# A change to a kernel

A Trainium2 kernel in raw Bass. Each change is traced through the code before it is run; then its result is given, and at the end why.

## The inputs

From the reference program:

~~~python
D_MODEL = 2048
BATCH = 1
SEQ = 256
DEPTH = 1
NSA_HEADS = 16
NSA_GROUPS = 4
NSA_HEADS_PER_GROUP = NSA_HEADS // NSA_GROUPS
NSA_HEAD_DIM = 64
NSA_ROPE_DIM = NSA_HEAD_DIM // 4
CMP_BLOCK = 32
CMP_STRIDE = 16
CMP_HIDDEN = 256
SEL_BLOCK = 64
SEL_TOPK = 16
WINDOW = 512
N_NSA_BRANCHES = 3
MLA_HEADS = 16
MLA_Q_RANK = 512
MLA_KV_RANK = 256
MLA_NOPE_DIM = 64
MLA_ROPE_DIM = 32
MLA_V_DIM = 64
PEER_HEADS = 8
PEER_N_KEYS = 128
PEER_N_EXPERTS = PEER_N_KEYS * PEER_N_KEYS
PEER_QUERY_DIM = 256
PEER_TOPK = 16
PEER_TOKEN_BLOCK = 128
N_BRANCHES = 2
ROPE_THETA = 500000.0
NORM_EPS = 1e-6
Q_BLOCK = 128
SEL_Q_BLOCK = 32
NEG_INF = -1e30
FORCE_BONUS = 1e4
IN_SIZES = (NSA_HEADS * NSA_HEAD_DIM,
            N_NSA_BRANCHES * 2 * NSA_GROUPS * NSA_HEAD_DIM,
            N_NSA_BRANCHES * NSA_HEADS,
            MLA_Q_RANK,
            MLA_KV_RANK,
            MLA_ROPE_DIM,
            N_BRANCHES * D_MODEL)
IN_COLS = sum(IN_SIZES)
~~~

The reference program's inputs, by name, type and shape:

~~~text
x: float32 [1, 256, 2048]
c: float32 [1, 2048]
positions: int32 [1, 256]
ada_w: float32 [1, 2048, 12288]
ada_b: float32 [1, 12288]
attn_pre_g: float32 [1, 2048]
attn_post_g: float32 [1, 2048]
w_in: float32 [1, 2048, 7504]
cmp_pe: float32 [1, 2, 32, 64]
cmp_w1: float32 [1, 2, 2048, 256]
cmp_b1: float32 [1, 2, 256]
cmp_w2: float32 [1, 2, 256, 64]
mla_q_norm_g: float32 [1, 512]
mla_w_q_up: float32 [1, 512, 1536]
mla_kv_norm_g: float32 [1, 256]
mla_w_kv_up: float32 [1, 256, 2048]
w_branch_nsa: float32 [1, 1024, 2048]
w_branch_mla: float32 [1, 1024, 2048]
w_out: float32 [1, 2048, 2048]
ffn_pre_g: float32 [1, 2048]
ffn_post_g: float32 [1, 2048]
peer_w_q: float32 [1, 2048, 2048]
peer_sub_keys: float32 [1, 8, 2, 128, 128]
peer_u: float32 [1, 16384, 2048]
peer_v: float32 [1, 16384, 2048]
~~~

## The kernel

This version passes the check below. Parts that the changes do not touch are left out, as marked.

~~~python
from contextlib import ExitStack
import numpy as np
import concourse.bass as bass
from concourse import mybir
ALU = mybir.AluOpType
ACT = mybir.ActivationFunctionType
AX_X = mybir.AxisListType.X
F32 = mybir.dt.float32
I32 = mybir.dt.int32
U32 = mybir.dt.uint32
P = 128
D = 2048
SEQ = 256
NT = SEQ // P
KD = D // P
NC = 512
HEADS, GROUPS, HD = 16, 4, 64
RPG = HEADS // GROUPS
NROPE, MROPE = 16, 32
CB, CS, CH = 32, 16, 256
NCMP = (SEQ - CB) // CS + 1
MQ, MKV, MN = 512, 256, 64
MD = MN + MROPE
# ... lines 24 to 30 left out
EPS = 1e-6
NEG = -1e30
NSA_SCALE = HD ** -0.5
MLA_SCALE = MD ** -0.5
PH, NK, TOPK = 8, 128, 16
RING = 8
BATCH = 4
WSLOTS = 8
ADA_SLOTS = 4
NSEG = 6
TWO_PI = 2.0 * np.pi
PI_PARTS = (6.28125, 0.0019340515136718750, 1.2556659146e-06)
MAGIC = 12582912.0
PI_CLAMP = 3.1415925
class Chain:
    def __init__(self, eng, sem):
        self.eng, self.sem, self.n, self.i, self.step = eng, sem, 0, None, 0
    def did(self, ins):
        ins.then_inc(self.sem, 1)
        self.n += 1
        return ins
    def wait(self):
        self.eng.wait_ge(self.sem, self.n if self.i is None else self.i * self.step + self.n)
    def link(self, ins):
        self.did(ins)
        self.wait()
    def enter(self, i, step):
        self.i, self.step, self.n0 = i, step, self.n
    def leave(self, times):
        assert self.n - self.n0 == self.step, (self.n - self.n0, self.step)
        self.n, self.i = self.n0 + times * self.step, None
def build(nc, x, c, positions, ada_w, ada_b, attn_pre_g, attn_post_g, w_in, cmp_pe, cmp_w1, cmp_b1, cmp_w2,
          mla_q_norm_g, mla_w_q_up, mla_kv_norm_g, mla_w_kv_up, w_branch_nsa, w_branch_mla, w_out,
          ffn_pre_g, ffn_post_g, peer_w_q, peer_sub_keys, peer_u, peer_v, out):
    mod_dram = nc.dram_tensor("mod_rows", [4, D], F32).ap()
# ... lines 66 to 68 left out
    def rows(w):
        return w.rearrange("l (j p) n -> p (l j) n", p=P)
# ... lines 71 to 75 left out
    with ExitStack() as ctx:
        def sem(name):
            return ctx.enter_context(nc.semaphore(name))
        KW = 256
        XR, WR, PR, GR, TR, AR, RR = 16, 32, 27, 32, 16, 36, 24
        WORK = 17
        total = XR + WR + PR + GR + TR + AR + RR + WORK
        arena = ctx.enter_context(nc.sbuf_tensor("arena", [P, total * KW], F32))
# ... lines 84 to 91 left out
        def at(off, *dims):
            n = int(np.prod(dims))
            v = arena[:, off:off + n]
            names = ["a", "b", "c", "d", "e"][:len(dims)]
            if len(dims) > 1:
                v = v.rearrange("p (" + " ".join(names) + ") -> p " + " ".join(names), **dict(zip(names, dims)))
            return v
        X = at(o_x, NT, D)
# ... lines 100 to 154 left out
        scores = at(o_a, NT, PH, 2 * NK)
        yacc = at(o_a + 16 * KW, D)
        gate_f_row = at(o_a + 24 * KW, D)
        sst = at(o_a + 32 * KW, 2, NK)
        stmp = at(o_a + 33 * KW, 2 * NK)
        cand = at(o_a + 32 * KW, TOPK, TOPK)
        onehot = at(o_a + 34 * KW, 2, TOPK, TOPK)
        diag = [at(o, P) for o in [o_p + 24 * KW + P * i for i in range(6)] + [o_k + 16 * KW + P * i for i in range(2)]]
# ... lines 163 to 165 left out
        Urow = [at(o, D) for o in slot_off[:RING]]
        Vrow = [at(o, D) for o in slot_off[RING:2 * RING]]
        def sb(name, shape, dt=F32):
            return ctx.enter_context(nc.sbuf_tensor(name, shape, dt))
        ident = sb("ident", [P, P])
        ones = sb("ones", [P, P])
        causal = sb("causal", [P, 2 * P])
        blocks = sb("blocks", [P, RPG])
        cmask = sb("cmask", [P, NT, NCMP])
        cmask01 = sb("cmask01", [P, NT, NCMP])
        sincos = sb("sincos", [P, 2, NT, 16])
        ang = sb("ang", [P, 3, NT * 16])
        freq = sb("freq", [P, 16])
# ... lines 179 to 182 left out
        msq = sb("msq", [P, 16])
# ... lines 184 to 196 left out
        top = sb("top", [P, 3, TOPK])
        topi = sb("topi", [P, 3, TOPK], U32)
        topf = sb("topf", [P, 2, TOPK])
        ab_u = sb("ab_u", [P, 2, TOPK], U32)
        ab_f = sb("ab_f", [P, 2, TOPK])
        i12 = sb("i12", [P, 2, TOPK])
        iota_i = sb("iota_i", [P, TOPK], I32)
        iota_f = sb("iota_f", [P, TOPK])
        exp_f = sb("exp_f", [P, TOPK])
        idx_next = sb("idx_next", [P, TOPK], U32)
        idx_now = sb("idx_now", [P, 2, TOPK], U32)
        gate_e = sb("gate_e", [P, TOPK])
        gate_s = sb("gate_s", [P, 4])
        gate_next = sb("gate_next", [P, TOPK])
# ... lines 211 to 214 left out
        PS = ctx.enter_context(nc.psum_tensor("PS", [P, 8, 512], F32))
        dve_done, act_done, pool_done = sem("dve_done"), sem("act_done"), sem("pool_done")
        dve_passed, pool_passed = sem("dve_passed"), sem("pool_passed")
# ... lines 218 to 223 left out
        msq_ready, root_ready = sem("msq_ready"), sem("root_ready")
# ... lines 225 to 243 left out
        grp_ready, grp_free = sem("grp_ready"), sem("grp_free")
# ... lines 245 to 248 left out
        q_out, sc_in, sc_out = sem("q_out"), sem("sc_in"), sem("sc_out")
        sst_ready, top_ready, gexp_ready, idx_ready, idx_taken = (sem("sst_ready"), sem("top_ready"), sem("gexp_ready"),
                                                                  sem("idx_ready"), sem("idx_taken"))
        u_in = [sem(f"u_in{i}") for i in range(RING)]
        v_in = [sem(f"v_in{i}") for i in range(RING)]
        u_free, v_free = sem("u_free"), sem("v_free")
        gelu_ready, coef_ready, diag_ready, y_free = sem("gelu_ready"), sem("coef_ready"), sem("diag_ready"), sem("y_free")
        out_ready, out_stored = sem("out_ready"), sem("out_stored")
        CH_MAIN, CH_TAIL, CH_GATE = 6, 1, 8
        CH_QUP, CH_KVUP = HEADS * MD // NC, HEADS * 2 * MN // NC
        TAIL = GM0 - CH_MAIN * NC
        N_QUP = CH_MAIN + CH_TAIL + CH_GATE
        N_KVUP = N_QUP + CH_QUP
        N_OUT = N_KVUP + CH_KVUP
        W_TAIL = CH_MAIN * 8
        W_GATE = W_TAIL + 8
        W_CMP = W_GATE + CH_GATE * 8
        W_QUP = W_CMP + 8
        W_KVUP = W_QUP + CH_QUP * 2
        W_BR = W_KVUP + CH_KVUP
        W_OUT = W_BR + 4 * 8
        W_PQ = W_OUT + 4 * 8
        TB_H, TB_CMP, TB_LAT, TB_O, TB_M, TB_SK, TB_H2 = 8, 1, 3, 8, 8, 4, 8
        NB_CMP = TB_H
        NB_LAT = NB_CMP + TB_CMP
        NB_O = NB_LAT + TB_LAT
        NB_M = NB_O + TB_O
        NB_SK = NB_M + TB_M
        NB_H2 = NB_SK + TB_SK
        NSA_UNITS = GROUPS * RPG * 2
        MLA_BODY = 8
        RMS_X, RMS_LAT, RMS_Y, RMS_X1, RMS_F = 0, 2, 6, 8, 10
        def banks_out(eng, n):
            eng.wait_ge(tr_out[0], (n + 1) // 2)
            if n // 2:
                eng.wait_ge(tr_out[1], n // 2)
        def oT_place(n):
            return 4 * (n // 2), n % 2
        def h_place(n):
            return 4 * (n % 4), n // 4
        block = ctx.enter_context(nc.Block())
        @block.sync
        def _(sp):
            for t in range(NT):
                sp.dma_start(X[:, t, :], x_v[:, t, :]).then_inc(x_in, 16)
            def load(m, src, cols=NC, first=False, i=None, step=0):
                if not first:
                    need = m - WSLOTS + 1
                    sp.wait_ge(w_used, need if i is None else i * step + need)
                sp.dma_start(wring[:, m % WSLOTS, :, 0:cols], src).then_inc(w_landed[m % WSLOTS], 16)
            for k in range(8):
                load(k, win_v[:, 2 * k:2 * k + 2, 0:NC], first=True)
            with sp.Fori(0, CH_MAIN - 1) as i:
                for k in range(8):
                    load(8 + k, win_v[:, 2 * k:2 * k + 2, bass.ds(i * NC + NC, NC)], i=i, step=8)
            for k in range(8):
                load(W_TAIL + k, win_v[:, 2 * k:2 * k + 2, CH_MAIN * NC:GM0], cols=TAIL)
            with sp.Fori(0, CH_GATE) as i:
                for k in range(8):
                    load(W_GATE + k, win_v[:, 2 * k:2 * k + 2, bass.ds(i * NC + GM0, NC)], i=i, step=8)
            for k in range(8):
                sp.wait_ge(w_used, W_CMP + k - WSLOTS + 1)
                sp.dma_start(w1ring[:, (W_CMP + k) % WSLOTS, :, :],
                             w1_v[:, k // 4, 4 * (k % 4):4 * (k % 4) + 4, :]).then_inc(w_landed[(W_CMP + k) % WSLOTS], 16)
            for n in range(CH_QUP):
                for k in range(2):
                    load(W_QUP + 2 * n + k, qup_v[:, 2 * k:2 * k + 2, n * NC:(n + 1) * NC])
            for n in range(CH_KVUP):
                load(W_KVUP + n, kvup_v[:, 0:2, n * NC:(n + 1) * NC])
            sp.wait_ge(mod_stored, 16 * 5)
            sp.wait_ge(o_free, 2 + NSA_UNITS + HEADS)
            sp.wait_ge(grp_free, 1 + GROUPS + HEADS // MLA_BODY)
            for dst, row, seg, gain in ((gate_a_row, 0, 2, attn_post_g), (shift_f_row, 1, 3, None),
                                        (scale_f_row, 2, 4, ffn_pre_g)):
                if row:
                    sp.wait_ge(row_used, row)
                sp.dma_start(dst, mod_dram[row, :].partition_broadcast(P)).then_inc(row_in, 16)
                sp.dma_start(bias_tmp, ada_b[0, seg * D:(seg + 1) * D].partition_broadcast(P)).then_inc(row_in, 16)
                if gain is not None:
                    sp.dma_start(gain_tmp, gain[0, :].partition_broadcast(P)).then_inc(row_in, 16)
            with sp.Fori(0, 4) as i:
                for k in range(8):
                    w_v = wn_v if k < 4 else wm_v
                    kk = 2 * (k % 4)
                    load(W_BR + k, w_v[:, kk:kk + 2, bass.ds(i * NC, NC)], i=i, step=8)
            for w0, w_v in ((W_OUT, wo_v), (W_PQ, wpq_v)):
                with sp.Fori(0, 4) as i:
                    for k in range(8):
                        load(w0 + k, w_v[:, 2 * k:2 * k + 2, bass.ds(i * NC, NC)], i=i, step=8)
                if w0 == W_OUT:
                    banks_out(sp, NB_M + TB_M)
                    sk_v = peer_sub_keys.rearrange("l h s n d -> (l h s) n d")
                    for k in range(2 * PH):
                        sp.dma_start(sk_raw[:, k, :], sk_v[k]).then_inc(sk_in, 16)
            sp.wait_ge(h2_ready, NT)
            sp.dma_start(gate_f_row, mod_dram[3, :].partition_broadcast(P)).then_inc(row_in, 16)
            sp.dma_start(bias_tmp, ada_b[0, 5 * D:6 * D].partition_broadcast(P)).then_inc(row_in, 16)
            sp.dma_start(yacc, ffn_post_g[0, :].partition_broadcast(P)).then_inc(row_in, 16)
            for t in range(NT):
                sp.wait_ge(out_ready, t + 1)
                sp.dma_start(out_v[:, t, :], X[:, t, :]).then_inc(out_stored, 16)
            sp.wait_ge(out_stored, 16 * NT)
# ... lines 351 to 353 left out
            def ada(j, seg, i=None):
                n = seg * KD + j
                if i is None:
                    src = ada_v[:, j, seg * D:(seg + 1) * D]
                    if n >= ADA_SLOTS:
                        pool.wait_ge(ada_used, n - ADA_SLOTS + 1)
                else:
                    src = ada_v[:, j, bass.ds(i * D + seg * D, D)]
                    pool.wait_ge(ada_used, i * KD + (n - ADA_SLOTS + 1))
                pool.dma_start(ada_ring[:, j % ADA_SLOTS, :], src).then_inc(ada_in[j % ADA_SLOTS], 16)
# ... lines 364 to 432 left out
            def unit(u, now):
                pool.wait_ge(idx_ready, u + 1)
                pool.sem_inc(pool_passed, 1)
                pool.tensor_copy(idx_now[:, now, :], idx_next[:, :]).then_inc(idx_taken, 1)
                pool.wait_ge(idx_taken, u + 2)
                pool.sem_inc(pool_passed, 1)
                for b in range(TOPK // BATCH):
                    for tab, ring, free, landed in ((u_tab, Urow, u_free, u_in), (v_tab, Vrow, v_free, v_in)):
                        pool.wait_ge(free, u * TOPK + (b + 1) * BATCH)
                        pool.sem_inc(pool_passed, 1)
                        for e in range(b * BATCH, (b + 1) * BATCH):
                            pool.indirect_dma_start(
                                ring[e % RING], None, tab,
                                bass.IndirectOffsetOnAxis(ap=idx_now[:, now, e:e + 1], axis=0)).then_inc(landed[e % RING], 16)
# ... lines 447 to 452 left out
        def _(act):
# ... lines 454 to 472 left out
            def root(n, col, cnt):
                act.wait_ge(msq_ready, n)
                nc.scalar.activation(rstd[:, col:col + cnt], msq[:, col:col + cnt], ACT.Sqrt).then_inc(root_ready, 1)
            def bank_out(n, dst, upto=4 * P):
                act.wait_ge(tr_done, n + 1)
                src = PS[:, 4 + n % 4, 0:upto]
                if len(dst.shape) == 3:
                    src = src.rearrange("p (a b) -> p a b", b=P)
                nc.scalar.copy(dst, src).then_inc(tr_out[0], 1)
# ... lines 482 to 484 left out
            def chunk_out(n, m_end, dst, func=ACT.Copy, i=None, step=0, tiles=0):
                act.wait_ge(w_used, m_end if i is None else i * (step * tiles) + m_end)
                for t in range(NT):
                    d = dst(t)
                    ins = nc.scalar.activation(d, PS[:, (n % 2) * 2 + t, 0:d.shape[-1]], func)
                ins.then_inc(pj_out, 1)
            def mod_out(r, i):
                act.wait_ge(ada_cols, i * 2 + (r + 3))
                act.wait_ge(mod_stored, i * 32 + 16 * (r + 1))
                nc.scalar.copy(mod_row[0:1, :].rearrange("p (a b) -> p a b", a=4), PS[0:1, 4:8, :]).then_inc(mod_ready, 1)
                act.wait_ge(mod_ready, i * 2 + (r + 2))
                act.dma_start(mod_dram[bass.ds(i * 2 + r, 1), :], mod_row[0:1, :]).then_inc(mod_stored, 16)
            with act.Fori(0, CH_MAIN // 2) as i:
                for k in range(2):
# ... lines 499 to 509 left out
            act.wait_ge(tr_done, NB_CMP + 1)
            nc.scalar.copy(cmp_cols[:, :], PS[:, 4 + NB_CMP % 4, 0:36]).then_inc(tr_out[0], 1)
            root(2, RMS_LAT, 4)
            bank_out(NB_LAT + 1, cqT[:, :, P:2 * P])
# ... lines 514 to 528 left out
            def softmax_exp(n, i, step, scale):
                ring = n % 2
                act.wait_ge(prob_in, i * step + (n + 1))
                for t in range(NT):
                    lo, hi = (0, P) if t == 0 else (P, 3 * P)
                    ins = nc.scalar.activation(s_prob[:, ring, lo:hi], s_prob[:, ring, lo:hi], ACT.Exp,
                                               bias=nmax[:, ring, t:t + 1], scale=scale,
                                               accum_out=ssum[:, n % 4, t:t + 1])
                ins.then_inc(prob_ready, 1)
            def probs_out(n, i, step):
                act.wait_ge(o_in, i * step + (n + 1))
                act.wait_ge(pt_in, i * step + (n + 3))
                nc.scalar.copy(probT[:, n % 2, :], PS[:, 2 + n % 2, 0:384]).then_inc(pt_ready, 1)
            U = 2 * RPG
            with act.Fori(0, GROUPS) as g:
                act.wait_ge(heads_in, g * 2 + 1)
                nc.scalar.copy(qT.rearrange("p a t b -> p (a t b)"), PS[:, 6, :]).then_inc(qT_ready, 1)
                act.wait_ge(cexp_in, g + 1)
                nc.scalar.activation(csc[:, :, :], csc[:, :, :], ACT.Exp, scale=NSA_SCALE).then_inc(cexp_ready, 1)
# ... lines 548 to 582 left out
            for n in range(8):
                act.wait_ge(sc_in, n + 1)
                nc.scalar.copy(scores[:, n // 4, 2 * (n % 4):2 * (n % 4) + 2, :],
                               PS[:, n, :].rearrange("p (h n) -> p h n", h=2)).then_inc(sc_out, 1)
            act.wait_ge(sc_out, 8)
            scores_v = scores.rearrange("p t h n -> p (t h) n")
            def fetch(u, src):
                nc.scalar.copy(sst.rearrange("p s n -> p (s n)"), src).then_inc(sst_ready, 1)
                act.wait_ge(top_ready, u + 1)
                nc.scalar.activation(gate_e[:, :], top[:, 2, :], ACT.Exp, bias=gate_s[:, 0:1],
                                     accum_out=gate_s[:, 1:2]).then_inc(gexp_ready, 1)
            def unit(u, last=False):
                if not last:
                    act.wait_ge(idx_ready, u + 1)
                    fetch(u + 1, scores_v[:, bass.ds(u + 1, 1), :].rearrange("p a n -> p (a n)"))
                for b in range(TOPK // BATCH):
                    cols = slice(b * BATCH, (b + 1) * BATCH)
                    act.wait_ge(u_free, u * TOPK + (RING + (b + 1) * BATCH))
                    nc.scalar.activation(act_g[:, cols], dots[:, cols], ACT.Gelu_apprx_tanh).then_inc(gelu_ready, 1)
                    act.wait_ge(v_free, u * TOPK + (b + 1) * BATCH)
                    act.wait_ge(coef_ready, u * 4 + (b + 1))
                    for e in range(b * BATCH, (b + 1) * BATCH):
                        nc.scalar.activation(diag[e % 8], ident[:, :], ACT.Copy,
                                             scale=coef[:, e:e + 1]).then_inc(diag_ready, 1)
            fetch(0, scores_v[:, 0, :])
            with act.Fori(0, PH) as u:
                unit(u)
            root(5, RMS_F, 1)
            with act.Fori(0, PH - 1) as u:
                unit(u + PH)
            unit(2 * PH - 1, True)
            root(6, RMS_F + 1, 1)
        @block.tensor
        def _(pe):
            def tile_ready(m, i=None, uses=0):
                v = 16 * (m // WSLOTS + 1)
                pe.wait_ge(w_landed[m % WSLOTS], v if i is None else i * (16 * uses) + v)
            def transposes(n, srcs):
                if n >= 4:
                    pe.wait_ge(tr_out[n % 2], n // 2 - 1)
                for k, s in enumerate(srcs):
                    r = s.shape[0]
                    ins = nc.tensor.transpose(PS[0:s.shape[1], 4 + n % 4, k * P:k * P + r], s, ident[0:r, 0:r])
                ins.then_inc(tr_done, 1)
            def column_sums(acc, m):
                for k in range(4):
                    ins = nc.tensor.matmul(PS[0:m, 4 + k, :], ones[:, 0:m], acc[:, k * NC:(k + 1) * NC],
                                           start=True, stop=True)
                ins.then_inc(ada_cols, 1)
            def chunk(n, m, lhs, ktiles, cols=NC, i=None, step=0):
                if i is not None:
                    pe.wait_ge(pj_out, i * step + (n - 1))
# ... lines 635 to 714 left out
            def score(n, i, step, q, k):
                pe.wait_ge(s_free, i * step + (n + 1))
                nc.tensor.matmul(PS[:, n % 2, 0:P], q(0), k(0, P), start=True, stop=True)
                nc.tensor.matmul(PS[:, n % 2, P:3 * P], q(1), k(0, 2 * P), start=True, stop=True).then_inc(s_in, 1)
            def turn(n, i, step):
                pe.wait_ge(prob_ready, i * step + (n + 1))
                pe.wait_ge(pt_ready, i * step + (n + 1))
                for k in range(3):
                    ins = nc.tensor.transpose(PS[:, 2 + n % 2, k * P:(k + 1) * P], s_prob[:, n % 2, k * P:(k + 1) * P],
                                              ident[:, :])
                ins.then_inc(pt_in, 1)
            def weigh(n, i, step, v):
                pe.wait_ge(pt_ready, i * step + (n + 3))
                pe.wait_ge(o_free, i * step + (n + 1))
                nc.tensor.matmul(PS[:, 4 + n % 2, 0:HD], probT[:, n % 2, 0:P], v(0), start=True, stop=True)
                nc.tensor.matmul(PS[:, 4 + n % 2, HD:2 * HD], probT[:, n % 2, P:2 * P], v(0), start=True, stop=False)
                nc.tensor.matmul(PS[:, 4 + n % 2, HD:2 * HD], probT[:, n % 2, 2 * P:3 * P], v(1),
                                 start=False, stop=True).then_inc(o_in, 1)
            pe.wait_ge(pj_out, 2 + N_OUT)
            U = 2 * RPG
# ... lines 735 to 776 left out
            M = MLA_BODY
            with pe.Fori(0, HEADS // M) as i:
                def turn_heads(r):
                    pe.wait_ge(m_staged, i * (3 * M) + 3 * (r + 1))
                    pe.wait_ge(mt_ready, i * M + (r + 1))
                    for k in range(4):
                        ins = nc.tensor.transpose(PS[0:MD, 6 + r % 2, k * P:(k + 1) * P], mst[:, r % 2, k // 2, k % 2, :],
                                                  ident[:, :])
                    ins.then_inc(mt_in, 1)
                turn_heads(0)
                for n in range(M + 2):
# ... lines 788 to 795 left out
                    if n >= 2:
                        weigh(NSA_UNITS + n - 2, i, M, lambda kt: kvm[:, kt, bass.ds(
                            i * (M * 2 * MN) + (n - 2) * 2 * MN + MN, MN)])
            pe.wait_ge(grp_free, 1 + GROUPS + HEADS // M)
            pe.wait_ge(o_free, 2 + NSA_UNITS + HEADS)
            for n in range(TB_O):
# ... lines 802 to 824 left out
            with pe.Fori(0, 2) as i:
                for k in range(2):
                    chunk(2 + N_OUT + k, W_OUT + 8 * k, mergedT, KD, i=i, step=2)
            pe.wait_ge(sk_in, 16 * 2 * PH)
            for n in range(TB_SK):
                transposes(NB_SK + n, [sk_raw[:, 4 * n + k, :] for k in range(4)])
# ... lines 831 to 852 left out
                for k in range(4):
                    hp = 4 * (n % 4) + k
                    ins = nc.tensor.matmul(PS[:, n, k * NK:(k + 1) * NK], qryT[:, hp, t * P:(t + 1) * P], skT[:, hp, :],
                                           start=True, stop=True)
                ins.then_inc(sc_in, 1)
            pe.wait_ge(sc_out, 8)
            def unit(u):
                pe.wait_ge(y_free, u + 1)
                for e in range(TOPK):
                    pe.wait_ge(v_in[e % RING], u * 32 + 16 * (e // RING + 1))
                    pe.wait_ge(diag_ready, u * TOPK + (e + 1))
                    for k in range(4):
                        ins = nc.tensor.matmul(PS[:, k, :], diag[e % 8], Vrow[e % RING][:, k * NC:(k + 1) * NC],
                                               start=(e == 0), stop=(e == TOPK - 1))
                    ins.then_inc(v_free, 1)
            with pe.Fori(0, 2 * PH) as u:
                unit(u)
        @block.vector
        def _(dve):
            v = nc.vector
            ch = Chain(dve, dve_done)
            link = ch.link
            for k, (s, n) in enumerate(((s_free, 2), (pt_in, 2), (o_in, 2), (o_free, 2), (pt_ready, 2), (mt_in, 2),
                                        (mt_ready, 2), (br_out, 2), (q_out, 2), (u_free, RING), (v_free, RING),
                                        (pj_out, 2), (mod_stored, 16), (mod_ready, 1))):
                v.memset(msq[:, k:k + 1], 0.0).then_inc(s, n)
            for k, s in enumerate((grp_free, idx_taken, y_free)):
                v.memset(rstd[:, k:k + 1], 0.0).then_inc(s, 1)
            def reduced(r, k):
                link(v.tensor_scalar(ang[:, 2, :], ang[:, k, :], 1.0 / TWO_PI, None, ALU.mult))
                link(v.tensor_scalar(ang[:, 2, :], ang[:, 2, :], MAGIC, None, ALU.add))
                link(v.tensor_scalar(ang[:, 2, :], ang[:, 2, :], MAGIC, None, ALU.subtract))
                for part in PI_PARTS:
                    link(v.scalar_tensor_tensor(out=ang[:, r, :], in0=ang[:, 2, :], scalar=-part, in1=ang[:, r, :],
                                                op0=ALU.mult, op1=ALU.add))
# ... lines 888 to 900 left out
            v.tensor_scalar(ang[:, 0:2, :], ang[:, 0:2, :], PI_CLAMP, -PI_CLAMP, ALU.min, ALU.max).then_inc(angle_ready, 1)
            def mean_square(col, src, junk):
                return v.tensor_tensor_reduce(junk, src, src, 1.0 / src.shape[-1], EPS, ALU.mult, ALU.add,
                                              msq[:, col:col + 1])
            def inverse_root(n, col, cnt):
                dve.wait_ge(root_ready, n)
                link(v.reciprocal(rstd[:, col:col + cnt], rstd[:, col:col + cnt]))
            dve.wait_ge(x_in, 16 * NT)
            ch.wait()
            for t in range(NT):
                ins = mean_square(RMS_X + t, X[:, t, :], h_tok[:, t, :])
            ins.then_inc(msq_ready, 1)
            inverse_root(1, RMS_X, NT)
            dve.wait_ge(silu_ready, 1)
            def segment(acc, uses, seg, i=None):
                for j in range(KD):
                    k = 16 * (uses + j // ADA_SLOTS + 1)
                    dve.wait_ge(ada_in[j % ADA_SLOTS], k if i is None else i * (16 * 2 * KD // ADA_SLOTS) + k)
                    w = ada_ring[:, j % ADA_SLOTS, :]
                    if j:
                        dve.wait_ge(ada_used, seg * KD + j if i is None else i * (2 * KD) + (seg * KD + j))
                        ins = v.scalar_tensor_tensor(out=acc, in0=w, scalar=csil[:, j:j + 1], in1=acc,
                                                     op0=ALU.mult, op1=ALU.add)
                    else:
                        ins = v.tensor_scalar(acc, w, csil[:, 0:1], None, ALU.mult)
                    ins.then_inc(ada_used, 1)
            segment(ada_acc[0], 0, 0)
            dve.wait_ge(ada_cols, 1)
            v.tensor_tensor(shift_row.rearrange("p (a b) -> p a b", a=4), shift_row.rearrange("p (a b) -> p a b", a=4),
                            PS[:, 4:8, :], ALU.add).then_inc(ada_taken, 1)
            segment(ada_acc[0], 4, 1)
            dve.wait_ge(ada_cols, 2)
            v.tensor_tensor(scale_row.rearrange("p (a b) -> p a b", a=4), scale_row.rearrange("p (a b) -> p a b", a=4),
                            PS[:, 4:8, :], ALU.add).then_inc(ada_taken, 1)
            dve.wait_ge(ada_taken, 2)
            link(v.scalar_tensor_tensor(out=scale_row, in0=scale_row, scalar=1.0, in1=gain_row, op0=ALU.add, op1=ALU.mult))
            def modulate(dst, src, col, scale, shift, ready):
                for t in range(NT):
                    link(v.scalar_tensor_tensor(out=dst[:, t, :], in0=src[:, t, :], scalar=rstd[:, col + t:col + t + 1],
                                                in1=scale, op0=ALU.mult, op1=ALU.mult))
                    v.tensor_tensor(dst[:, t, :], dst[:, t, :], shift, ALU.add).then_inc(ready, 1)
            modulate(h_tok, X, RMS_X, scale_row, shift_row, htok_ready)
            def bank_out(n, dst):
                dve.wait_ge(tr_done, n + 1)
                v.tensor_copy(dst, PS[:, 4 + n % 4, :].rearrange("p (a b) -> p a b", b=P)).then_inc(tr_out[1], 1)
# ... lines 946 to 949 left out
            with dve.Fori(0, 2) as i:
                for k in range(2):
                    dve.wait_ge(ada_cols, i * 2 + (k + 1))
                    segment(ada_acc[1 - k], 4 * (2 + k), 2 + k, i)
            def rotate(parts, tmp, sin, cos):
                for a, b in [parts]:
                    v.tensor_tensor(tmp[0], a, cos, ALU.mult)
                    v.tensor_tensor(tmp[1], b, sin, ALU.mult)
                    v.tensor_tensor(tmp[2], b, cos, ALU.mult)
                    link(v.tensor_tensor(tmp[3], a, sin, ALU.mult))
                    v.tensor_tensor(a, tmp[0], tmp[1], ALU.subtract)
                    return v.tensor_tensor(b, tmp[2], tmp[3], ALU.add)
# ... lines 962 to 1029 left out
            def mask_max(n, i, step):
                r = n % 2
                dve.wait_ge(s_in, i * step + (n + 1))
                dve.wait_ge(pt_in, i * step + (n + 1))
                dve.sem_inc(dve_passed, 1)
                v.tensor_tensor_reduce(s_prob[:, r, 0:P], PS[:, r, 0:P], causal[:, P:2 * P], 1.0, NEG * 3, ALU.add,
                                       ALU.max, smax[:, r, 0:1])
                v.tensor_tensor_reduce(s_prob[:, r, P:3 * P], PS[:, r, P:3 * P], causal[:, :], 1.0, NEG * 3, ALU.add,
                                       ALU.max, smax[:, r, 1:2]).then_inc(s_free, 1)
                dve.wait_ge(s_free, i * step + (n + 3))
            def minus_max(n, scale):
                v.tensor_scalar(nmax[:, n % 2, :], smax[:, n % 2, :], -scale, None, ALU.mult).then_inc(prob_in, 1)
# ... lines 1042 to 1055 left out
            U = 2 * RPG
            with dve.Fori(0, GROUPS) as g:
# ... lines 1058 to 1079 left out
                v.tensor_tensor(Pc[:, :, :, 0:NCMP], csc4, cm01, ALU.mult).then_inc(cprob_ready, 1)
                dve.wait_ge(grp_free, g + 1)
                for n in range(U + 2):
                    if n < U:
# ... lines 1084 to 1098 left out
            M = MLA_BODY
            with dve.Fori(0, HEADS // M) as i:
                ch.enter(i, 8)
                def heads_out(r):
                    dve.wait_ge(mt_in, i * M + (r + 3))
                    v.tensor_copy(mT[0:MD, r % 2, :, :].rearrange("p a b -> p (a b)"), PS[0:MD, 6 + r % 2, :]).then_inc(
                        mt_ready, 1)
                dve.wait_ge(grp_free, i + (GROUPS + 1))
                heads_out(0)
                for n in range(M + 2):
# ... lines 1109 to 1123 left out
            def mod_row_in(dst, landed, gain, plus_one):
                dve.wait_ge(row_in, landed)
                link(v.tensor_tensor(dst, dst, bias_tmp, ALU.add))
                if gain is not None:
                    link(v.scalar_tensor_tensor(out=dst, in0=dst, scalar=1.0 if plus_one else 0.0, in1=gain,
                                                op0=ALU.add, op1=ALU.mult))
# ... lines 1130 to 1133 left out
            with dve.Fori(0, 2) as i:
                ch.enter(i, 8)
                for c_ in range(2):
# ... lines 1137 to 1146 left out
                    dve.wait_ge(br_out, i * 2 + (c_ + 3))
                    ch.wait()
                    for t in range(NT):
                        ins = v.tensor_tensor(merged[:, t, cols], mtmp[:, t, 0, :], mtmp[:, t, 1, :], ALU.add)
                    link(ins)
                ch.leave(2)
            ch.wait()
            v.memset(smax[:, 0, :], 0.0).then_inc(merged_ready, 1)
            for n in range(NB_M + 1, NB_M + TB_M, 2):
# ... lines 1156 to 1158 left out
            for t in range(NT):
                ins = mean_square(RMS_Y + t, y[:, t, :], at(o_t + 8 * t * KW, D))
            ins.then_inc(msq_ready, 1)
            for n in range(NB_SK + 1, NB_SK + TB_SK, 2):
                bank_out(n, skT[:, 4 * (n - NB_SK):4 * (n - NB_SK) + 4, :])
            inverse_root(3, RMS_Y, NT)
            def add_branch(t, src, col, row):
                link(v.scalar_tensor_tensor(out=src, in0=src, scalar=rstd[:, col:col + 1], in1=row,
                                            op0=ALU.mult, op1=ALU.mult))
                return v.tensor_tensor(X[:, t, :], X[:, t, :], src, ALU.add)
            for t in range(NT):
                link(add_branch(t, y[:, t, :], RMS_Y + t, gate_a_row))
            for t in range(NT):
                ins = mean_square(RMS_X1 + t, X[:, t, :], at(o_t + 8 * t * KW, D))
            ins.then_inc(msq_ready, 1)
            inverse_root(4, RMS_X1, NT)
            modulate(h2, X, RMS_X1, scale_f_row, shift_f_row, h2_ready)
            for n in range(NB_H2 + 1, NB_H2 + TB_H2, 2):
                a, t = h_place(n - NB_H2)
                bank_out(n, hT[:, a:a + 4, t * P:(t + 1) * P])
            mod_row_in(gate_f_row, 128 + 48, yacc, False)
            dve.wait_ge(consts, 7)
            link(v.tensor_copy(iota_f[:, :], iota_i[:, :]))
            def settled():
                ch.wait()
                dve.sem_inc(dve_passed, 1)
            def top16(row, values, work):
                ch.did(v.max(top[:, row, 0:8], values))
                settled()
                v.max_index(topi[:, row, 0:8], top[:, row, 0:8], values)
                ch.did(v.match_replace(work, top[:, row, 0:8], values, -3e38))
                settled()
                ch.did(v.max(top[:, row, 8:16], work))
                settled()
                ch.did(v.max_index(topi[:, row, 8:16], top[:, row, 8:16], work))
                settled()
            TOPK_STEPS = 22
            def topk(u):
                dve.wait_ge(idx_taken, u + 1)
                dve.wait_ge(sst_ready, u + 1)
                dve.sem_inc(dve_passed, 1)
                for s in range(2):
                    top16(s, sst[:, s, :], stmp[:, 0:NK])
                link(v.tensor_tensor(cand, top[:, 0, :].unsqueeze(2).to_broadcast([P, TOPK, TOPK]),
                                     top[:, 1, :].unsqueeze(1).to_broadcast([P, TOPK, TOPK]), ALU.add))
                dve.sem_inc(dve_passed, 1)
                top16(2, cand.rearrange("p a b -> p (a b)"), stmp)
                v.tensor_scalar(gate_s[:, 0:1], top[:, 2, 0:1], -1.0, None, ALU.mult).then_inc(top_ready, 1)
                ch.did(v.tensor_scalar(ab_u[:, 0, :], topi[:, 2, :], 4, None, ALU.logical_shift_right))
                ch.did(v.tensor_scalar(ab_u[:, 1, :], topi[:, 2, :], TOPK - 1, None, ALU.bitwise_and))
                link(v.tensor_copy(topf[:, :, :], topi[:, 0:2, :]))
                link(v.tensor_copy(ab_f[:, :, :], ab_u[:, :, :]))
                link(v.tensor_tensor(onehot, ab_f[:, :, :].unsqueeze(3).to_broadcast([P, 2, TOPK, TOPK]),
                                     iota_f[:, :].unsqueeze(1).unsqueeze(1).to_broadcast([P, 2, TOPK, TOPK]), ALU.is_equal))
                link(v.tensor_tensor(onehot, onehot, topf[:, :, :].unsqueeze(2).to_broadcast([P, 2, TOPK, TOPK]), ALU.mult))
                link(v.tensor_reduce(i12[:, :, :], onehot, AX_X, ALU.add))
                v.scalar_tensor_tensor(out=idx_next[:, :], in0=i12[:, 0, :], scalar=float(NK), in1=i12[:, 1, :],
                                       op0=ALU.mult, op1=ALU.add).then_inc(idx_ready, 1)
                dve.wait_ge(gexp_ready, u + 1)
                link(v.reciprocal(gate_s[:, 2:3], gate_s[:, 1:2]))
                link(v.tensor_scalar(gate_next[:, :], gate_e[:, :], gate_s[:, 2:3], None, ALU.mult))
            def unit(u, t, last=False):
                link(v.tensor_copy(gate_now[:, :], gate_next[:, :]))
                if not last:
                    topk(u + 1)
                def coefs(b):
                    cols = slice(b * BATCH, (b + 1) * BATCH)
                    dve.wait_ge(gelu_ready, u * 4 + (b + 1))
                    v.tensor_tensor(coef[:, cols], act_g[:, cols], gate_now[:, cols], ALU.mult).then_inc(coef_ready, 1)
                for b in range(TOPK // BATCH):
                    for e in range(b * BATCH, (b + 1) * BATCH):
                        dve.wait_ge(u_in[e % RING], u * 32 + 16 * (e // RING + 1))
                        row = Urow[e % RING]
                        v.tensor_tensor_reduce(row, row, h2[:, t, :], 1.0, 0.0, ALU.mult, ALU.add,
                                               dots[:, e:e + 1]).then_inc(u_free, 1)
                    if b:
                        coefs(b - 1)
                coefs(TOPK // BATCH - 1)
                dve.wait_ge(v_free, u * TOPK + (RING + TOPK))
                y4 = yacc.rearrange("p (a b) -> p a b", a=4)
                v.tensor_tensor(y4, y4, PS[:, 0:4, :], ALU.add).then_inc(y_free, 1)
            def finish(t):
                dve.wait_ge(y_free, 1 + (t + 1) * PH)
                v.tensor_tensor_reduce(PS[:, 4:8, :].rearrange("p a b -> p (a b)"), yacc, yacc, 1.0 / D, EPS, ALU.mult,
                                       ALU.add, msq[:, RMS_F + t:RMS_F + t + 1]).then_inc(msq_ready, 1)
                inverse_root(5 + t, RMS_F + t, 1)
                add_branch(t, yacc, RMS_F + t, gate_f_row).then_inc(out_ready, 1)
            topk(0)
            link(v.memset(yacc, 0.0))
            with dve.Fori(0, PH) as u:
                ch.enter(u, TOPK_STEPS + 1)
                unit(u, 0)
                ch.leave(PH)
            finish(0)
            dve.wait_ge(out_ready, 1)
            link(v.memset(yacc, 0.0))
            with dve.Fori(0, PH - 1) as u:
                ch.enter(u, TOPK_STEPS + 1)
                unit(u + PH, 1)
                ch.leave(PH - 1)
            unit(2 * PH - 1, 1, last=True)
            finish(1)
_INS = ["x", "c", "positions", "ada_w", "ada_b", "attn_pre_g", "attn_post_g", "w_in", "cmp_pe", "cmp_w1", "cmp_b1",
        "cmp_w2", "mla_q_norm_g", "mla_w_q_up", "mla_kv_norm_g", "mla_w_kv_up", "w_branch_nsa", "w_branch_mla", "w_out",
        "ffn_pre_g", "ffn_post_g", "peer_w_q", "peer_sub_keys", "peer_u", "peer_v"]
def kernel(**inputs):
# ... lines 1265 to 1270 left out
    for name in _INS:
        a = _np.ascontiguousarray(inputs[name])
        arrays[f"in_{name}_dram"] = a
        args.append(nc.dram_tensor(f"in_{name}_dram", a.shape, _mybir.dt.from_np(a.dtype), kind="ExternalInput").ap())
    out = nc.dram_tensor("out_0_dram", (1, SEQ, D), _mybir.dt.float32, kind="ExternalOutput").ap()
# ... lines 1276 to 1279 left out
~~~

## The check

Each version is built for the chip and then run in the instruction-level simulator with its race detector on. The run must end, and the outputs must be finite and agree with the reference within bounds. A version can fail by a data race, a semaphore race, a deadlock, NaN or inf, wrong values, a read of memory that it has not written, or a refusal by the build. The simulator fills memory that was never written with NaN and refuses most reads of bytes that still belong to an earlier tile. The race detector takes semaphore waits and drains, with what follows from them, as order. Queue order serves between TensorE's matmuls and transposes, except in the row-tile case below; on another engine it does not order a compute instruction's write after an earlier compute instruction's read, whatever the distance. It also counts as data races, when nothing orders them, two engines on one PSUM bank and 32-partition quadrant, reads included; two matmuls from different row tiles of one tiling mode into one bank and quadrant; and two Pool instructions in which different Q7 cores both read or both write the same 16 partitions, the cores being counted from each operand's start partition. A wait on an engine's compute instruction covers its earlier compute instructions. Most reads of SBUF or PSUM bytes last written under another tensor's name are refused, padding included.

## Change 1, to the kernel above

~~~diff
--- before.py
+++ after.py
@@ -169,6 +169,7 @@
             return ctx.enter_context(nc.sbuf_tensor(name, shape, dt))
         ident = sb("ident", [P, P])
         ones = sb("ones", [P, P])
+        zeros = ones[:, :]
         causal = sb("causal", [P, 2 * P])
         blocks = sb("blocks", [P, RPG])
         cmask = sb("cmask", [P, NT, NCMP])
@@ -252,7 +253,8 @@
         u_in = [sem(f"u_in{i}") for i in range(RING)]
         v_in = [sem(f"v_in{i}") for i in range(RING)]
         u_free, v_free = sem("u_free"), sem("v_free")
-        gelu_ready, coef_ready, diag_ready, y_free = sem("gelu_ready"), sem("coef_ready"), sem("diag_ready"), sem("y_free")
+        gelu_ready, coef_ready, diag_ready, y_ready = sem("gelu_ready"), sem("coef_ready"), sem("diag_ready"), sem("y_ready")
+        zeros_ready = sem("zeros_ready")
         out_ready, out_stored = sem("out_ready"), sem("out_stored")
         CH_MAIN, CH_TAIL, CH_GATE = 6, 1, 8
         CH_QUP, CH_KVUP = HEADS * MD // NC, HEADS * 2 * MN // NC
@@ -604,13 +606,20 @@
                     for e in range(b * BATCH, (b + 1) * BATCH):
                         nc.scalar.activation(diag[e % 8], ident[:, :], ACT.Copy,
                                              scale=coef[:, e:e + 1]).then_inc(diag_ready, 1)
+            def y_out(t):
+                act.wait_ge(v_free, RING + (t + 1) * PH * TOPK)
+                if t:
+                    act.wait_ge(out_ready, t)
+                nc.scalar.copy(yacc.rearrange("p (a b) -> p a b", a=4), PS[:, 4 * t:4 * t + 4, :]).then_inc(y_ready, 1)
             fetch(0, scores_v[:, 0, :])
             with act.Fori(0, PH) as u:
                 unit(u)
+            y_out(0)
             root(5, RMS_F, 1)
             with act.Fori(0, PH - 1) as u:
                 unit(u + PH)
             unit(2 * PH - 1, True)
+            y_out(1)
             root(6, RMS_F + 1, 1)
         @block.tensor
         def _(pe):
@@ -856,17 +865,21 @@
                                            start=True, stop=True)
                 ins.then_inc(sc_in, 1)
             pe.wait_ge(sc_out, 8)
-            def unit(u):
-                pe.wait_ge(y_free, u + 1)
+            def unit(u, bank):
                 for e in range(TOPK):
                     pe.wait_ge(v_in[e % RING], u * 32 + 16 * (e // RING + 1))
                     pe.wait_ge(diag_ready, u * TOPK + (e + 1))
                     for k in range(4):
-                        ins = nc.tensor.matmul(PS[:, k, :], diag[e % 8], Vrow[e % RING][:, k * NC:(k + 1) * NC],
-                                               start=(e == 0), stop=(e == TOPK - 1))
+                        ins = nc.tensor.matmul(PS[:, bank + k, :], diag[e % 8], Vrow[e % RING][:, k * NC:(k + 1) * NC],
+                                               start=False, stop=False, skip_group_check=True)
                     ins.then_inc(v_free, 1)
-            with pe.Fori(0, 2 * PH) as u:
-                unit(u)
+            pe.wait_ge(zeros_ready, 1)
+            for bank in range(8):
+                nc.tensor.matmul(PS[:, bank, :], zeros, scores[:, 0, 0:2, :].rearrange("p h n -> p (h n)"),
+                                 start=True, stop=True)
+            for t in range(NT):
+                with pe.Fori(0, PH) as u:
+                    unit(u + t * PH, 4 * t)
         @block.vector
         def _(dve):
             v = nc.vector
@@ -876,7 +889,7 @@
                                         (mt_ready, 2), (br_out, 2), (q_out, 2), (u_free, RING), (v_free, RING),
                                         (pj_out, 2), (mod_stored, 16), (mod_ready, 1))):
                 v.memset(msq[:, k:k + 1], 0.0).then_inc(s, n)
-            for k, s in enumerate((grp_free, idx_taken, y_free)):
+            for k, s in enumerate((grp_free, idx_taken)):
                 v.memset(rstd[:, k:k + 1], 0.0).then_inc(s, 1)
             def reduced(r, k):
                 link(v.tensor_scalar(ang[:, 2, :], ang[:, k, :], 1.0 / TWO_PI, None, ALU.mult))
@@ -1177,6 +1190,7 @@
                 a, t = h_place(n - NB_H2)
                 bank_out(n, hT[:, a:a + 4, t * P:(t + 1) * P])
             mod_row_in(gate_f_row, 128 + 48, yacc, False)
+            v.memset(zeros, 0.0).then_inc(zeros_ready, 1)
             dve.wait_ge(consts, 7)
             link(v.tensor_copy(iota_f[:, :], iota_i[:, :]))
             def settled():
@@ -1192,35 +1206,40 @@
                 settled()
                 ch.did(v.max_index(topi[:, row, 8:16], top[:, row, 8:16], work))
                 settled()
+            def topk_parts(u):
+                def halves(s):
+                    if s == 0:
+                        dve.wait_ge(idx_taken, u + 1)
+                        dve.wait_ge(sst_ready, u + 1)
+                        dve.sem_inc(dve_passed, 1)
+                    top16(s, sst[:, s, :], stmp[:, 0:NK])
+                def candidates():
+                    link(v.tensor_tensor(cand, top[:, 0, :].unsqueeze(2).to_broadcast([P, TOPK, TOPK]),
+                                         top[:, 1, :].unsqueeze(1).to_broadcast([P, TOPK, TOPK]), ALU.add))
+                    dve.sem_inc(dve_passed, 1)
+                    top16(2, cand.rearrange("p a b -> p (a b)"), stmp)
+                    v.tensor_scalar(gate_s[:, 0:1], top[:, 2, 0:1], -1.0, None, ALU.mult).then_inc(top_ready, 1)
+                def experts():
+                    ch.did(v.tensor_scalar(ab_u[:, 0, :], topi[:, 2, :], 4, None, ALU.logical_shift_right))
+                    ch.did(v.tensor_scalar(ab_u[:, 1, :], topi[:, 2, :], TOPK - 1, None, ALU.bitwise_and))
+                    link(v.tensor_copy(topf[:, :, :], topi[:, 0:2, :]))
+                    link(v.tensor_copy(ab_f[:, :, :], ab_u[:, :, :]))
+                    link(v.tensor_tensor(onehot, ab_f[:, :, :].unsqueeze(3).to_broadcast([P, 2, TOPK, TOPK]),
+                                         iota_f[:, :].unsqueeze(1).unsqueeze(1).to_broadcast([P, 2, TOPK, TOPK]),
+                                         ALU.is_equal))
+                    link(v.tensor_tensor(onehot, onehot, topf[:, :, :].unsqueeze(2).to_broadcast([P, 2, TOPK, TOPK]),
+                                         ALU.mult))
+                    link(v.tensor_reduce(i12[:, :, :], onehot, AX_X, ALU.add))
+                    v.scalar_tensor_tensor(out=idx_next[:, :], in0=i12[:, 0, :], scalar=float(NK), in1=i12[:, 1, :],
+                                           op0=ALU.mult, op1=ALU.add).then_inc(idx_ready, 1)
+                    dve.wait_ge(gexp_ready, u + 1)
+                    link(v.reciprocal(gate_s[:, 2:3], gate_s[:, 1:2]))
+                    link(v.tensor_scalar(gate_next[:, :], gate_e[:, :], gate_s[:, 2:3], None, ALU.mult))
+                return [lambda: halves(0), lambda: halves(1), candidates, experts]
             TOPK_STEPS = 22
-            def topk(u):
-                dve.wait_ge(idx_taken, u + 1)
-                dve.wait_ge(sst_ready, u + 1)
-                dve.sem_inc(dve_passed, 1)
-                for s in range(2):
-                    top16(s, sst[:, s, :], stmp[:, 0:NK])
-                link(v.tensor_tensor(cand, top[:, 0, :].unsqueeze(2).to_broadcast([P, TOPK, TOPK]),
-                                     top[:, 1, :].unsqueeze(1).to_broadcast([P, TOPK, TOPK]), ALU.add))
-                dve.sem_inc(dve_passed, 1)
-                top16(2, cand.rearrange("p a b -> p (a b)"), stmp)
-                v.tensor_scalar(gate_s[:, 0:1], top[:, 2, 0:1], -1.0, None, ALU.mult).then_inc(top_ready, 1)
-                ch.did(v.tensor_scalar(ab_u[:, 0, :], topi[:, 2, :], 4, None, ALU.logical_shift_right))
-                ch.did(v.tensor_scalar(ab_u[:, 1, :], topi[:, 2, :], TOPK - 1, None, ALU.bitwise_and))
-                link(v.tensor_copy(topf[:, :, :], topi[:, 0:2, :]))
-                link(v.tensor_copy(ab_f[:, :, :], ab_u[:, :, :]))
-                link(v.tensor_tensor(onehot, ab_f[:, :, :].unsqueeze(3).to_broadcast([P, 2, TOPK, TOPK]),
-                                     iota_f[:, :].unsqueeze(1).unsqueeze(1).to_broadcast([P, 2, TOPK, TOPK]), ALU.is_equal))
-                link(v.tensor_tensor(onehot, onehot, topf[:, :, :].unsqueeze(2).to_broadcast([P, 2, TOPK, TOPK]), ALU.mult))
-                link(v.tensor_reduce(i12[:, :, :], onehot, AX_X, ALU.add))
-                v.scalar_tensor_tensor(out=idx_next[:, :], in0=i12[:, 0, :], scalar=float(NK), in1=i12[:, 1, :],
-                                       op0=ALU.mult, op1=ALU.add).then_inc(idx_ready, 1)
-                dve.wait_ge(gexp_ready, u + 1)
-                link(v.reciprocal(gate_s[:, 2:3], gate_s[:, 1:2]))
-                link(v.tensor_scalar(gate_next[:, :], gate_e[:, :], gate_s[:, 2:3], None, ALU.mult))
             def unit(u, t, last=False):
                 link(v.tensor_copy(gate_now[:, :], gate_next[:, :]))
-                if not last:
-                    topk(u + 1)
+                parts = [] if last else topk_parts(u + 1)
                 def coefs(b):
                     cols = slice(b * BATCH, (b + 1) * BATCH)
                     dve.wait_ge(gelu_ready, u * 4 + (b + 1))
@@ -1231,27 +1250,22 @@
                         row = Urow[e % RING]
                         v.tensor_tensor_reduce(row, row, h2[:, t, :], 1.0, 0.0, ALU.mult, ALU.add,
                                                dots[:, e:e + 1]).then_inc(u_free, 1)
-                    if b:
-                        coefs(b - 1)
-                coefs(TOPK // BATCH - 1)
-                dve.wait_ge(v_free, u * TOPK + (RING + TOPK))
-                y4 = yacc.rearrange("p (a b) -> p a b", a=4)
-                v.tensor_tensor(y4, y4, PS[:, 0:4, :], ALU.add).then_inc(y_free, 1)
+                    if parts:
+                        parts[b]()
+                    coefs(b)
             def finish(t):
-                dve.wait_ge(y_free, 1 + (t + 1) * PH)
-                v.tensor_tensor_reduce(PS[:, 4:8, :].rearrange("p a b -> p (a b)"), yacc, yacc, 1.0 / D, EPS, ALU.mult,
-                                       ALU.add, msq[:, RMS_F + t:RMS_F + t + 1]).then_inc(msq_ready, 1)
+                dve.wait_ge(y_ready, t + 1)
+                v.tensor_tensor_reduce(PS[:, 4 * t:4 * t + 4, :].rearrange("p a b -> p (a b)"), yacc, yacc, 1.0 / D, EPS,
+                                       ALU.mult, ALU.add, msq[:, RMS_F + t:RMS_F + t + 1]).then_inc(msq_ready, 1)
                 inverse_root(5 + t, RMS_F + t, 1)
                 add_branch(t, yacc, RMS_F + t, gate_f_row).then_inc(out_ready, 1)
-            topk(0)
-            link(v.memset(yacc, 0.0))
+            for part in topk_parts(0):
+                part()
             with dve.Fori(0, PH) as u:
                 ch.enter(u, TOPK_STEPS + 1)
                 unit(u, 0)
                 ch.leave(PH)
             finish(0)
-            dve.wait_ge(out_ready, 1)
-            link(v.memset(yacc, 0.0))
             with dve.Fori(0, PH - 1) as u:
                 ch.enter(u, TOPK_STEPS + 1)
                 unit(u + PH, 1)
~~~

### Trace

1. Hunks in order.
- `zeros = ones[:, :]`: a second name for the ones tensor.
- Semaphores: `y_free` becomes `y_ready`, and `zeros_ready` is new.
- ACT: `y_out(t)` copies PSUM banks 4t to 4t+3 into `yacc` after `v_free`, and for t=1 after `out_ready`. ACT's `fetch` and `unit` are unchanged.
- PE: the `y_free` wait is gone. Eight zeroing matmuls run first, then units accumulate with `start=False` into banks 0-3 (t=0) or 4-7 (t=1).
- DVE set-up: the `y_free` memset is dropped, and a memset of `zeros` increments `zeros_ready`.
- DVE top-k: `topk(u)` is split into four parts, and part b runs in batch b before `coefs(b)`.
- DVE unit end: the `v_free` wait and the `yacc` add are gone.
- `finish` waits `y_ready` and puts its junk output in banks 4t to 4t+3. Both `yacc` memsets are gone.

2. Does the memset of `zeros` overtake a matmul that needs ones? `column_sums` reads `ones` and increments `ada_cols`. ACT's `mod_out` waits `ada_cols` at 3, 4, 5, 6, and its DMAs raise `mod_stored` from 16 to 16+64=80. SP waits `mod_stored` at `16 * 5`=80 before it issues the row loads, and DVE waits `row_in` in `mod_row_in` just before the memset. Every printed use of `ones` is therefore finished. Uses in left-out lines cannot be judged.

3. Zeroing matmuls. The stationary operand is [128,128] fp32. The moving operand `scores[:, 0, 0:2, :]` is 2*256=512 columns, one bank of output. `pe.wait_ge(zeros_ready, 1)` covers the memset. `pe.wait_ge(sc_out, 8)` covers both ACT's writes of `scores` and its reads of all eight banks. The PSUM page of the Trainium skill says that a first matmul clears the bank's bits and then sets those it writes. Later matmuls with `start=False` therefore add onto zero. Finite scores times zero give zero, so the seed is sound.

4. `y_out` counts. `v_free` starts at RING=8 and gains 16 per unit. After eight units it is 8+128=136, and `RING + (0 + 1) * PH * TOPK` is 136. For t=1 the wait is 264, which is 8+256. While ACT reads banks 0-3, PE may be in banks 4-7, which are different banks. `finish(0)` writes junk to banks 0-3 after `y_ready` 1, behind ACT's read. The second copy into `yacc` waits `out_ready` 1, which sits on the last DVE read of `yacc`. The gain value in `yacc` was read before DVE's later `top_ready` and `idx_ready` increments, which ACT has waited for. No conflict appears here.

5. Slot reuse without `y_free`. `diag[e % 8]` is written after `v_free >= u*16 + (b+1)*4`, meaning that PE has finished u*16+4b-4 rows. The previous user of the batch's last slot is row u*16+4b-5, so that count covers it. `dots` is rewritten after the previous unit's `gelu_ready` wait. `act_g` is rewritten by ACT after its `coef_ready` wait.

6. The interleaved top-k needs a run by hand against ACT, since DVE now waits for gelu before top-k is finished. Before the loop, `topk_parts(0)` runs in full. It waits `sst_ready` 1, `fetch(0)` supplies that, `top_ready` becomes 1, ACT's exp follows, and `idx_ready` becomes 1. All four parts run straight through, so this section ends normally.

7. Unit 0 on ACT: `act.wait_ge(idx_ready, u + 1)` passes at 1. Next is `fetch(u + 1, ...)`, the call for unit 1. It copies `sst` and makes `sst_ready` 2. It then meets `act.wait_ge(top_ready, u + 1)` with its argument 1, so it needs `top_ready >= 2`. The first gelu, the only source of `gelu_ready`, stands after that fetch in ACT's stream.

8. Unit 0 on DVE, b=0: `gate_now` is copied, and four dot products wait on `u_in` and raise `u_free`. `parts[0]()` is `halves(0)` with argument 1. It waits `idx_taken` 2, which Pool's unit 0 gives without needing ACT, and `sst_ready` 2, which step 7 gives. It runs one `top16`. Then `coefs(0)` executes `dve.wait_ge(gelu_ready, u * 4 + (b + 1))`, that is `gelu_ready >= 1`.

9. Can either wait be met? `top_ready` reaches 2 only in `candidates`, which is `parts[2]` at b=2, after `coefs(0)` and `coefs(1)`. `gelu_ready` reaches 1 only after ACT leaves `fetch` for unit 1. No set-up memset seeds `gelu_ready` or `top_ready`: the list has neither. In the old order `topk(u + 1)` ran before any `coefs`, so ACT got `top_ready` 2 first. Now DVE holds at `gelu_ready >= 1` with value 0, and ACT holds at `top_ready >= 2` with value 1. Both streams execute waits in program order, so neither goes on. PE waits for `diag_ready` 1 and Pool for later ring frees, so nothing else can release them. The cycle is the same on every schedule.

10. Remaining place: `gate_now`. `coefs(3)` reads it and only increments `coef_ready`. The next unit opens with `link(v.tensor_copy(gate_now[:, :], gate_next[:, :]))`. The removed `v_free` wait used to bring DVE's own read back through ACT and PE. Now nothing stands between that read and the write, and queue order does not serve on Vector under the check. This would be a write-after-read race, but its second access belongs to unit 1, which is never reached.

11. Chain count per unit: each `top16` has 4 did or link steps, hence 12. The candidate add is 1, the two `ab_u` steps 2, `topf`, `ab_f`, two `onehot` and `i12` 5, and the gates 2, giving 22. The `gate_now` copy makes 23, equal to `TOPK_STEPS + 1`. The assertion in `leave` holds, so the build is not stopped there.

12. Weighing: the zero seed, the bank split and `y_out` all close. The `gate_now` race is real but lies behind the stop in unit 0. The certain and earlier fault is the cross-wait between `coefs(0)` on DVE and `fetch` for unit 1 on ACT. The forecast is a deadlock in the first expert unit.

Verdict before the run: it deadlocks (chance of passing: 2 in 100).

### Result

The version deadlocked.

~~~text
DeadlockException: Deadlock detected!
simulate(): machine quiescent with 33 timeline(s) still parked — deadlock:
  core 0 I-1049: parked on SemWait { wait: SyncWait { sync_type: semaphore, id: 204, ant_name: Some("v_free"), wait_mode: sem_ge_reg, wait_value: None, wait_reg: Some("Pool_tmp_1032") }, receive_overhead_ns: 8 }
  core 0 I-1839: parked on SemWait { wait: SyncWait { sync_type: semaphore, id: 183, ant_name: Some("top_ready"), wait_mode: sem_ge_reg, wait_value: None, wait_reg: Some("Activation_tmp_1836") }, receive_overhead_ns: 8 }
  core 0 I-3726: parked on SemWait { wait: SyncWait { sync_type: semaphore, id: 207, ant_name: Some("diag_ready"), wait_mode: sem_ge_reg, wait_value: None, wait_reg: Some("PE_tmp_3723") }, receive_overhead_ns: 29 }
  core 0 I-503: parked on SemWait { wait: SyncWait { sync_type: semaphore, id: 210, ant_name: Some("out_ready"), wait_mode: sem_ge_imm, wait_value: Some(1), wait_reg: None }, receive_overhead_ns: 0 }
  core 0 I-5254: parked on SemWait { wait: SyncWait { sync_type: semaphore, id: 205, ant_name: Some("gelu_ready"), wait_mode: sem_ge_reg, wait_value: None, wait_reg: Some("DVE_tmp_5251") }, receive_overhead_ns: 7 }
[cut]
~~~

## Trying a fix

Steps 7 to 9 found this: ACT is the timeline parked on `top_ready`, inside `fetch` for unit 1, and DVE the one on `gelu_ready`, in `coefs(0)`. The `v_free`, `diag_ready` and `out_ready` waits only follow. The race of step 10 on `gate_now` is mended too.

~~~diff
--- before.py
+++ after.py
@@ -591,4 +591,5 @@
             def fetch(u, src):
                 nc.scalar.copy(sst.rearrange("p s n -> p (s n)"), src).then_inc(sst_ready, 1)
+            def gate_exp(u):
                 act.wait_ge(top_ready, u + 1)
                 nc.scalar.activation(gate_e[:, :], top[:, 2, :], ACT.Exp, bias=gate_s[:, 0:1],
@@ -607,4 +608,6 @@
                         nc.scalar.activation(diag[e % 8], ident[:, :], ACT.Copy,
                                              scale=coef[:, e:e + 1]).then_inc(diag_ready, 1)
+                    if b == 2 and not last:
+                        gate_exp(u + 1)
             def y_out(t):
                 act.wait_ge(v_free, RING + (t + 1) * PH * TOPK)
@@ -613,4 +616,5 @@
                 nc.scalar.copy(yacc.rearrange("p (a b) -> p a b", a=4), PS[:, 4 * t:4 * t + 4, :]).then_inc(y_ready, 1)
             fetch(0, scores_v[:, 0, :])
+            gate_exp(0)
             with act.Fori(0, PH) as u:
                 unit(u)
@@ -1254,4 +1258,5 @@
                         parts[b]()
                     coefs(b)
+                dve.wait_ge(coef_ready, u * 4 + TOPK // BATCH)
             def finish(t):
                 dve.wait_ge(y_ready, t + 1)
~~~

ACT now stages `sst`, serves gelu and diagonals for batches 0 to 2, then takes the exp. DVE raises `top_ready` before `coefs(2)` and needs `gexp_ready` only in batch 3, so the cycle is gone. The closing wait on `coef_ready` orders the `gate_now` read before its overwrite and adds no chain step. The remaining risk is the zero seed, with `start=False` on closed groups, and any left-out use of `ones`. Chance of passing: 84 in 100.

The patched version passed the check.

The pass confirms that no wait cycle is left, and that the zero seed and the `ones` memset hold under this check; the patched version was not run on a chip. Moving the exp cures the deadlock and keeps the interleaving, but ties the exp behind the diagonals of b=2; by the printed waits, straight after that batch's gelu would also do. The closing `coef_ready` wait was not tested alone, so its need is not proven by a run.

## Why change 1 failed

The deciding rule comes from the code: each stream meets its waits in program order, and nothing seeds either semaphore. Before change 1, ACT had the same order, but `topk(u + 1)` ran in full before any `coefs`, so the exp got its count first.

For `gate_now` the rule is the check's: on Vector, queue order does not put a write after an earlier read. The removed `v_free` wait, reached through ACT and PE, did that before.

A chip would hang too (not run): the Trainium skill's page "Debugging Trainium Hangs" names an unsatisfiable set of semaphore waits as a usual cause.

The trace in hindsight. The forecast was right, and by the real cause: steps 7 to 9 decide it, and the parked `v_free` and `diag_ready` waits match step 9. Step 2 leaves uses of `ones` in left-out lines open; the patched version keeps that memset, so under this check that doubt is settled. Step 10 named a second fault, the `gate_now` write after `coefs(3)`. The patched version closes it with `dve.wait_ge(coef_ready, u * 4 + TOPK // BATCH)`; no run shows it as a reported race.

To carry over. When one engine's work is split and interleaved with waits on a second engine, list the second engine's waits in program order and check that each new wait's producer does not stand behind a wait fed by a later part; also check what ordering a removed wait gave to the engine's own reads.
